# A change to a kernel

A Trainium2 kernel in raw Bass for eight cores. Each change is traced through the code before it is run; then its result is given, and at the end why.

## The inputs

From the reference program:

~~~python
D_MODEL = 2048
BATCH = 1
SEQ = 512
DEPTH = 1
CHUNK = 64
Q_BLOCK = 128
MIX_WIDTH = D_MODEL
RWKV_HEAD_DIM = 64
RWKV_WIDTH = MIX_WIDTH // 2
RWKV_HEADS = RWKV_WIDTH // RWKV_HEAD_DIM
DECAY_LORA = 96
ICLR_LORA = 96
GATE_LORA = 256
GN_EPS = 64e-5
QK_NOPE_DIM = 128
QK_ROPE_DIM = 64
V_HEAD_DIM = 128
MLA_WIDTH = MIX_WIDTH - RWKV_WIDTH
MLA_HEADS = MLA_WIDTH // V_HEAD_DIM
Q_LORA_RANK = 512
KV_LORA_RANK = 256
ROPE_THETA = 10000.0
D_FF = 5632
CONV_WIDTH = 3
NORM_EPS = 1e-6
N_MOD = 6
RWKV_COLS = 3 * RWKV_WIDTH + DECAY_LORA + ICLR_LORA + GATE_LORA
MLA_COLS = Q_LORA_RANK + KV_LORA_RANK + QK_ROPE_DIM
IN_COLS = RWKV_COLS + MLA_COLS
kernel_name = "hybrid_rwkv7_mla_convffn_block"
~~~

The reference program's inputs, by name, type and shape, before any split over the cores:

~~~text
x: float32 [1, 512, 2048]
c: float32 [1, 2048]
positions: int32 [1, 512]
w_mod: float32 [1, 2048, 12288]
b_mod: float32 [1, 12288]
g_pre_mix: float32 [1, 2048]
w_in: float32 [1, 2048, 4352]
mu_shift: float32 [1, 3520]
w0: float32 [1, 1024]
w_decay_up: float32 [1, 96, 1024]
a0: float32 [1, 1024]
w_iclr_up: float32 [1, 96, 1024]
w_gate_up: float32 [1, 256, 1024]
k_k: float32 [1, 1024]
k_a: float32 [1, 1024]
r_k: float32 [1, 16, 64]
ln_x_g: float32 [1, 1024]
ln_x_b: float32 [1, 1024]
q_norm_g: float32 [1, 512]
w_q_up: float32 [1, 512, 1536]
kv_norm_g: float32 [1, 256]
w_kv_up: float32 [1, 256, 2048]
w_out: float32 [1, 2048, 2048]
g_post_mix: float32 [1, 2048]
g_pre_ffn: float32 [1, 2048]
w_ffn_up: float32 [1, 2048, 11264]
conv_w: float32 [1, 3, 11264]
conv_b: float32 [1, 11264]
w_ffn_down: float32 [1, 5632, 2048]
g_post_ffn: float32 [1, 2048]
~~~

## The kernel

This version passes the check below. Parts that the changes do not touch are left out, as marked.

~~~python
import math
from contextlib import ExitStack
import concourse.bass as bass
from concourse import mybir
import numpy as np
F32 = mybir.dt.float32
F32R = mybir.dt.float32r
I32 = mybir.dt.int32
ALU = mybir.AluOpType
ACT = mybir.ActivationFunctionType
AX_X = mybir.AxisListType.X
P = 128
D = 2048
T = 512
KD = D // P
CH = 64
NCH = T // CH
# ... lines 18 to 30 left out
HALO = 2
NT_OWN = CH + HALO
# ... lines 33 to 41 left out
FGROUPS = FF // T
UPU = KD // 2
DNU = T // P
# ... lines 45 to 80 left out
    con = np.zeros((P, NCON), np.float32)
    def put(name, a):
        con[:, CON[name]:CON[name] + a.shape[1]] = a
# ... lines 84 to 119 left out
        at = (nc.sbuf_base + 63) // 64 * 64
        self.h = at
        self.z = self.h + 2 * KD * T * 4
        self.con = self.z + KD * T * 4
# ... lines 124 to 128 left out
    def put(self, name, shape, dtype, offset):
        size = 4
        for n in shape[1:]:
            size *= n
        assert offset + size <= self.end, (name, offset + size - self.end)
        if dtype == F32 and offset >= self.work:
            if self.whole is None:
                self.whole = self.nc.alloc_sbuf_tensor_at("work", [P, (self.end - self.work) // 4], F32,
                                                          offset=self.work)
            start = (offset - self.work) // 4
            view = self.whole[:, start:start + size // 4]
            if len(shape) == 3:
                view = view.rearrange("p (a n) -> p a n", n=shape[2])
            if len(shape) == 4:
                view = view.rearrange("p (a b n) -> p a b n", b=shape[2], n=shape[3])
            return view, (offset + size + 63) // 64 * 64
        return self.nc.alloc_sbuf_tensor_at(name, shape, dtype, offset=offset), (offset + size + 63) // 64 * 64
def build_program(nc, d, out):
    with ExitStack() as ctx:
        mem = Mem(nc)
# ... lines 149 to 158 left out
        m["vec"], at = mem.put("vec", [P, NVEC], F32, at)
        m["mod"], at = mem.put("mod", [P, NMOD], F32, at)
        m["gs"], at = mem.put("gs", [P, 2 * KD], F32, at)
        m["omm"], at = mem.put("omm", [P, 28], F32, at)
# ... lines 163 to 167 left out
        m["persist"] = (mem.end - 3 * NPAIR * NT_OWN * 4) // 64 * 64
        at = m["persist"]
        for name in ("y_rwkv", "rwkv_gate", "rwkv_bonus"):
            m[name], at = mem.put(name, [P, NPAIR, NT_OWN], F32, at)
# ... lines 172 to 178 stand in the diff
def con(m, name, n=None):
    at = CON[name]
    return m["con"][:, at:at + (n or P)]
def vec(m, name, i=0):
    return m["vec"][:, bass.ds(i + VEC[name], 1)]
# ... lines 184 to 187 left out
def over(ap, n):
    w = ap.shape[1]
    return ap.rearrange("p (a w) -> p a w", a=1).broadcast_to([ap.shape[0], n, w])
# ... lines 191 to 199 left out
def rotary_angles(dve, m, s, pos, ang, turns, rest):
# ... lines 201 to 226 left out
    step(dve.tensor_tensor(ang[:], ang[:], rest[:], ALU.add))
# ... lines 228 to 234 left out
SHARE = {"start": 10, "first": 8, "second": 3, "solve": 4, "solved": 5, "chain": 3, "end": 1}
STAGE_PRODUCTS = 4 * UNIT_PRODUCTS
assert sum((SHARE["start"], 5 * SHARE["first"], 5 * SHARE["second"], SHARE["solve"], SHARE["solved"],
            (NCH - 1) * SHARE["chain"], SHARE["end"])) == STAGE_PRODUCTS
# ... lines 239 to 242 left out
def stage_mix(nc, mem, m, d):
    NL = len(LEVELS)
    names = ("con", "c_loaded", "vecs", "valid", "kept", "set", "sig", "silu", "squared", "summed", "root", "rstd",
             "pos", "ang", "sin_in", "sin_out", "consts", "z_scaled", "gs", "made", "masked", "hi", "h_lo",
             "mod_summed", "hi_ready", "lo_ready", "unit_used",
             "own", "scaled", "lat", "gd_turned", "latg", "lat_ready", "latg_ready", "kv",
# ... lines 249 to 255 stand in the diff
            s[f"x_loaded{j}"] = nc.alloc_semaphore(f"mx_x_loaded{j}")
        for j in range(MSLOTS):
# ... lines 258 to 261 left out
        def chunks(ap):
            return ap.rearrange("p (c t) -> p c t", t=CH)
        z, bank = m["z"], m["bank"]
        Kc, Bc, Ac, X, XT, tq = (chunks(z[:, n, :]) for n in range(6))
        low = [z[:, 6 + n, :].rearrange("p (a n) -> p a n", a=4) for n in range(2)]
        sw, L, a, t1, kk, k, t2, v_odd = (z[:, 8 + n, :] for n in range(8))
        y_out, gate, bonus = m["y_rwkv"], m["rwkv_gate"], m["rwkv_bonus"]
        Kt, at = mem.put("mx_Kt", [P, NCH, CH], F32, mem.work)
        Bt, at = mem.put("mx_Bt", [P, NCH, CH], F32, at)
        Vt, at = mem.put("mx_Vt", [P, NCH, CH], F32, at)
        AW, at = mem.put("mx_AW", [P, NCH, P], F32, at)
        MT, at = mem.put("mx_MT", [P, NCH, CH], F32, at)
        AkT, at = mem.put("mx_AkT", [P, NCH, CH], F32, at)
        TU, at = mem.put("mx_TU", [P, NCH, P], F32, at)
        GT, at = mem.put("mx_GT", [P, NCH, CH], F32, at)
# ... lines 277 to 289 stand in the diff
        own, at = mem.put("mx_own", [P, OWN_COLS], F32, at)
        silu, at = mem.put("mx_silu", [P, D], F32, at)
        buf, at = mem.put("mx_mods", [P, MSLOTS, D], F32, at)
        assert at <= m["persist"], at - m["persist"]
        v = (v_even[:], v_odd)
        pos, at = mem.put("mx_pos", [P, T], I32, mem.work)
        ang, at = mem.put("mx_ang", [P, T], F32, at)
        turns, at = mem.put("mx_turns", [P, T], F32, at)
        rest, at = mem.put("mx_rest", [P, T], F32, at)
        tables, at = mem.put("mx_tables", [P, 2, T], F32, at)
        tmp, at = mem.put("mx_h", [P, 4, T], F32, at)
        sq, at = mem.put("mx_sq", [P, 2, T], F32, at)
        rstd, at = mem.put("mx_rstd", [P, T], F32, at)
        valid, at = mem.put("mx_valid", [P, T], F32, at)
        row_c = tmp.rearrange("p a n -> p (a n)")
        HALF = (slice(0, CH), slice(CH, P))
# ... lines 306 to 315 stand in the diff
            c = VEC[name] - VEC["w0"] + p
            return m["half"][:, c:c + 1]
        def omm(c):
# ... lines 319 to 324 stand in the diff
            return d["pieces"][u] if u < PIECES else d["w_in"][u - PIECES]
        def unit_width(u):
            return PIECE if u < PIECES else UNIT
        @blk.sync
        def _(sp):
# ... lines 330 to 347 left out
            sp.dma_start(row_c, d["c_row"].broadcast_to([P, D])).then_inc(s["c_loaded"], 16)
            sp.dma_start(m["vec"][:], d["vec"]).then_inc(s["vecs"], 16)
# ... lines 350 to 377 left out
            for p in range(NPAIR):
                mods = list(range(2 * KD + p * PAIR_MODS + MSLOTS, min(2 * KD + (p + 1) * PAIR_MODS + MSLOTS, MODS)))
                units = [stage_unit(p + 3, j) for j in range(4)]
                after = (2, 4, 5)
                if p == NPAIR - 1:
                    units = list(range(stage_unit(LAST_STAGE, 4), UNITS_IN))
                    after = (1, 3, 3)
# ... lines 385 to 410 left out
        def _(act):
            def round_unit(u):
# ... lines 413 to 416 left out
                act.activation(m["w_hi"][:, u % 2, 0:w], m["w_raw"][:, u % 2, 0:w], ACT.Copy).then_inc(s["hi_ready"], 1)
# ... lines 418 to 424 left out
            def rounded(n):
                act.wait_ge(s["masked"], n + 1)
                act.activation(m["h_hi"][:, n, :], tmp[:, n % 4, :], ACT.Copy).then_inc(s["hi"], 1)
            def squared_keys(q):
                act.wait_ge(s["kv"], 2 * q + 1)
# ... lines 430 to 436 stand in the diff
            def norm_root(q):
                act.wait_ge(s["ss"], q + 1)
# ... lines 439 to 444 left out
            def exponents(q):
                act.wait_ge(s["scan_x"], q + 1)
                if q:
                    act.wait_ge(s["rt"], q)
                act.activation(e_in[:], L[:, LAST], ACT.Exp, scale=-DECAY_C).then_inc(s["e_in"], 1)
                act.activation(dCs[:, q % 2, :], chunks(L)[:, :, CH - 1], ACT.Exp, scale=-DECAY_C).then_inc(s["e_in"], 1)
                act.activation(t1, t1, ACT.Exp, scale=-DECAY_C).then_inc(s["e_ex"], 1)
                act.wait_ge(s["e_in"], 2 * q + 2)
# ... lines 453 to 464 left out
            act.activation(m["unit"][:], con(m, "ident"), ACT.Copy).then_inc(s["consts"], 1)
            act.activation(chunks(m["eyes"][:]), over(con(m, "eye", CH), NCH), ACT.Copy).then_inc(s["consts"], 1)
# ... lines 467 to 484 left out
            for n in range(4):
                act.activation(own[:, n * OCOLS:(n + 1) * OCOLS], bank[3 + n][:, 0:OCOLS], ACT.Copy).then_inc(s["own"], 1)
# ... lines 487 to 490 left out
            act.wait_ge(s["latg"], 2)
            act.activation(latg[:], latg[:], ACT.Sigmoid).then_inc(s["latg_ready"], 1)
# ... lines 493 to 500 left out
            def pair(p):
                q = p + 1
                ahead = q < NPAIR
                def level(l):
                    if l < NL - 1:
                        act.wait_ge(s["xp"], p * (NL - 1) + l + 1)
                        act.activation(X, chunks(b_x[:]), ACT.Copy).then_inc(s["xe"], 1)
                    act.wait_ge(s["xtp"], p * NL + l + 1)
                    act.activation(XT, chunks(b_xt[:]), ACT.Copy).then_inc(s["xte"], 1)
                def turned(n, dst):
                    act.wait_ge(s["tr"], p * 5 + n + 1)
                    act.activation(dst, chunks(b_y[:]), ACT.Copy).then_inc(s["tre"], 1)
                if ahead:
                    squared_keys(q)
                    decay_tanh(q)
                    gate_kept(q)
                level(0)
                turned(0, Vt[:])
# ... lines 519 to 522 left out
                turned(1, AW[:, :, 0:CH])
                round_unit(stage_unit(p + 2, 2))
                level(2)
                turned(2, Kt[:])
# ... lines 527 to 529 left out
                turned(3, Bt[:])
# ... lines 531 to 533 left out
                turned(4, AW[:, :, CH:P])
                level(4)
                if not ahead:
                    round_unit(stage_unit(LAST_STAGE, 5))
                act.wait_ge(s["tu"], 2 * p + 1)
                act.activation(TU[:, 0:4, :], four(b_t[:]), ACT.Copy).then_inc(s["tu_a"], 1)
# ... lines 540 to 546 stand in the diff
                        round_unit(stage_unit(p + 3, 0))
# ... lines 548 to 554 stand in the diff
            for p in range(NPAIR):
                pair(p)
        @blk.vector
        def _(dve):
            scaled = [0]
            def shifted(dst, src, c, name):
                n = dst.shape[1]
                scaled[0] += 1
                dve.tensor_scalar(dst, src, omm(c), None, ALU.mult).then_inc(s["scaled"], 1)
# ... lines 564 to 569 stand in the diff
                dve.tensor_tensor_reduce(buf[:, u % MSLOTS, :], buf[:, u % MSLOTS, :], silu[:], 1.0,
                                         vec(m, "b_mod", c), ALU.mult, ALU.add,
                                         accum_out=m["mod"][:, c:c + 1]).then_inc(s["mod_summed"], 1)
# ... lines 573 to 579 left out
            def keys(f):
# ... lines 581 to 583 left out
                if f < KV_STAGES:
                    shifted(k, b_k[:], 8 + f, "kv")
                else:
                    dve.tensor_copy(z[:, (12, 14)[f - KV_STAGES], :], b_k[:]).then_inc(s["lat_kept"], 1)
            def values(f):
                dve.wait_ge(s["unit_used"], stage_unit(f, 3) + 1 if f else PIECES)
                if f < KV_STAGES:
                    if f >= 2:
                        dve.wait_ge(s["tr"], 5 * (f - 2) + 1)
                        dve.wait_ge(s["bonus"], f - 1)
                    shifted(v[f % 2], b_v[:], 16 + f, "kv")
                else:
# ... lines 596 to 602 stand in the diff
                dve.wait_ge(s["norm_root"], q + 1)
                dve.reciprocal(norms[:], norms[:]).then_inc(s["norm"], 1)
            def decay_sums(q):
                dve.wait_ge(s["sw_in"], q + 1)
                dve.tensor_scalar(sw, sw, 0.5, 0.5, ALU.mult, ALU.add).then_inc(s["sw"], 1)
                dve.wait_ge(s["sw"], q + 1)
                dve.tensor_tensor_scan(L, con(m, "reset", T), sw, 0.0, ALU.mult, ALU.add).then_inc(s["L"], 1)
                dve.wait_ge(s["L"], q + 1)
                dve.tensor_tensor(t1, L, sw, ALU.subtract).then_inc(s["scan_x"], 1)
            def normed_keys(q):
                dve.wait_ge(s["spread"], q + 1)
                dve.scalar_tensor_tensor(out=kk, in0=k, scalar=vec(m, "k_k", q), in1=b_wide[:], op0=ALU.mult,
                                         op1=ALU.mult).then_inc(s["kk"], 1)
            def kept_keys(q):
                dve.wait_ge(s["a_in"], q + 1)
                dve.tensor_scalar(t2, a, -1.0, half_bias("k_a", q), ALU.add, ALU.mult).then_inc(s["t2"], 1)
                dve.wait_ge(s["t2"], q + 1)
                dve.wait_ge(s["kk"], q + 1)
                dve.scalar_tensor_tensor(out=k, in0=t2, scalar=1.0, in1=k, op0=ALU.add, op1=ALU.mult).then_inc(s["k2"], 1)
# ... lines 622 to 628 stand in the diff
            def a_tile(q):
                dve.wait_ge(s["e_ex"], q + 1)
                if q:
                    dve.wait_ge(s["tr"], 5 * (q - 1) + 2)
                dve.scalar_tensor_tensor(out=Ac, in0=chunks(kk), scalar=-1.0, in1=chunks(t1), op0=ALU.mult,
                                         op1=ALU.mult).then_inc(s["ac"], 1)
            def k_tile(q):
                dve.wait_ge(s["e_inv"], q + 1)
                if q:
                    dve.wait_ge(s["tr"], 5 * (q - 1) + 3)
                dve.tensor_tensor(Kc, chunks(k), chunks(L), ALU.mult).then_inc(s["kc"], 1)
            def b_tile(q):
                dve.wait_ge(s["b"], q + 1)
                if q:
                    dve.wait_ge(s["tr"], 5 * (q - 1) + 4)
# ... lines 644 to 650 stand in the diff
            dve.memset(m["eps"][:, 0:1], EPS)
            dve.memset(m["eps"][:, 1:2], GN_EPS)
# ... lines 653 to 658 left out
            dve.tensor_scalar(m["omm"][:], m["vec"][:, VEC["mu"]:VEC["mu"] + 28], -1.0, 1.0, ALU.mult, ALU.add)
            dve.tensor_scalar(m["half"][:], m["vec"][:, VEC["w0"]:VEC["w0"] + 4 * NPAIR], 0.5, None,
# ... lines 661 to 663 left out
            for n in range(KD):
# ... lines 665 to 667 left out
                dve.scalar_tensor_tensor(out=m["gs"][:, n:n + 1], in0=m["mod"][:, KD + n:KD + n + 1], scalar=1.0,
                                         in1=vec(m, "g_pre_mix", n), op0=ALU.add, op1=ALU.mult).then_inc(s["gs"], 1)
# ... lines 670 to 682 left out
            shifted(lat2[:], bank[7][:], 26, "lat")
            shifted(lat3[:], bank[0][:], 27, "lat")
# ... lines 685 to 691 stand in the diff
            inverse_norm(0)
            decay_sums(0)
# ... lines 694 to 703 left out
            values(1)
            def pair(p):
# ... lines 706 to 708 left out
                def after(name, i=0, n=1):
                    dve.wait_ge(s[name], p * n + (i + 1))
                def level(l):
# ... lines 712 to 732 stand in the diff
                sum_mod(next(mods))
                level(1)
# ... lines 735 to 752 left out
                after("tu", 1, 2)
                dve.tensor_copy(TU[:, 4:NCH, :], four(b_x[:])).then_inc(s["tu_d"], 1)
# ... lines 755 to 764 stand in the diff
                    own_bonus(q)
                sum_mod(next(mods))
# ... lines 767 to 769 left out
                if p + 2 < LAST_STAGE:
                    values(p + 2)
# ... lines 772 to 774 left out
            dve.tensor_copy(own[:, 0:T], b_v[:]).then_inc(s["q_kept"], 1)
            dve.wait_ge(s["q_turned"], 1)
# ... lines 777 to 789 stand in the diff
            def piece(n, i):
                u = 2 * n + i
                pe.wait_ge(s["lo_ready"], u + 1)
                for part in range(3):
                    w, h = split(part)
                    first, last = n == 0 and part == 0, n == KD - 1 and part == 2
                    for j in range(2):
                        pe.matmul(bank[3 + 2 * i + j][:, 0:OCOLS], h[:, n, OWN], w[:, u % 2, j * OCOLS:(j + 1) * OCOLS],
                                  start=first, stop=last)
                    for j in range(2):
                        at_ = 2 * OCOLS + j * P
                        mm = pe.matmul((b_wide, b_small, b_k, b_v)[2 * i + j][:], w[:, u % 2, at_:at_ + P], h[:, n, :],
                                       start=first, stop=last)
                mm.then_inc(s["unit_used"], 1)
            def product(f, x):
# ... lines 805 to 811 left out
                if x % (2 * UNIT_PRODUCTS) == 0:
                    if f < LAST_STAGE:
                        pe.wait_ge(s["kv"], 2 * (f - 1) + 1 + x // (2 * UNIT_PRODUCTS))
                    else:
                        pe.wait_ge(s["lat_kept"], 1 + x // (2 * UNIT_PRODUCTS))
# ... lines 817 to 832 left out
            def small(q):
# ... lines 834 to 839 left out
                for b in range(T // P):
                    at_ = SS_AT.start + 2 * b
# ... lines 842 to 855 left out
            def rk_sum(q):
                pe.wait_ge(s["rk"], q + 1)
                pe.matmul(b_small[:, RK_AT], con(m, "heads"), rkp[:], start=True, stop=True).then_inc(s["rk_sum"], 1)
# ... lines 859 to 893 left out
            def pair(p):
# ... lines 895 to 901 left out
                def after(name, i=0, n=1):
                    pe.wait_ge(s[name], p * n + (i + 1))
# ... lines 904 to 941 stand in the diff
                fill("start")
# ... lines 943 to 977 stand in the diff
                fill("second")
# ... lines 979 to 1013 stand in the diff
                pair(p)
            pe.wait_ge(s["q_kept"], 1)
            for n in range(4):
                mm = pe.transpose(b_small[:, n * P:(n + 1) * P], own[:, n * P:(n + 1) * P], con(m, "ident"))
            mm.then_inc(s["q_turned"], 1)
# ... lines 1019 to 1033 left out
def stage_attention(nc, mem, m, d):
    NT, NH = LATQ + LATKV + 1, 8
# ... lines 1036 to 1039 left out
    with nc.cleanup_on_exit(), ExitStack() as ctx:
        s = {n: nc.alloc_semaphore("at_" + n) for n in names}
        k, at = mem.put("at_k", [P, NH, T], F32, mem.h)
        v, at = mem.put("at_v", [P, T // P, NH * P], F32, at)
        wq, at = mem.put("at_wq", [P, LATQ, 12 * P], F32, at)
        q, at = mem.put("at_q", [P, NH, QB], F32, at)
        qh, at = mem.put("at_qh", [P, NH, QB], F32, at)
        wk, at = mem.put("at_wk", [P, LATKV, NH * P], F32, mem.ring)
        wv, at = mem.put("at_wv", [P, LATKV, NH * P], F32, at)
        tables, at = mem.put("at_tables", [P, 2, T], F32, at)
        rot, at = mem.put("at_rot", [P, 2, T], F32, at)
        sq, _ = mem.put("at_sq", [P, NT - 1, T], F32, mem.h)
        rstd, _ = mem.put("at_rstd", [P, 2, T], F32, mem.h + NH * T * 4)
        pr, at = mem.put("at_pr", [P, 2, T], F32, mem.h + 2 * NH * T * 4)
        pt, at = mem.put("at_pt", [P, 2, T], F32, at)
        qr, at = mem.put("at_qr", [P, 4 * QB], F32, at)
        m["y_mla"], _ = mem.put("y_mla", [P, NH, NT_OWN], F32, mem.ring + 4 * NH * P * 4)
        z, bank, y_mla = m["z"], m["bank"], m["y_mla"]
        late = z[:, KD - 1, :]
        GN = (slice(0, NPAIR // 2), slice(NPAIR // 2, NPAIR))
        y, gate, bonus = m["y_rwkv"], m["rwkv_gate"], m["rwkv_bonus"]
# ... lines 1061 to 1068 left out
        HALF = (slice(0, CH), slice(CH, P))
        OWN = slice(Q0, T)
        PROJ = (3, 4, 5, 7)
# ... lines 1072 to 1075 left out
        def four(ap):
            return ap.rearrange("p (a n) -> p a n", n=P)
# ... lines 1078 to 1181 left out
        def _(act):
# ... lines 1183 to 1198 left out
            dst = [k[:, h, :] for h in range(NH)] + [q[:, 0:4, :], q[:, 4:8, :], qr[:]]
            dst += [v[:, t, half * T:(half + 1) * T] for t in range(T // P) for half in range(2)]
            for n in range(NPROJ):
                act.wait_ge(s["proj"], n + 1)
                src = bank[PROJ[n % 4]][:]
                act.activation(dst[n], four(src) if NH <= n < NH + 2 else src, ACT.Copy).then_inc(s["evac"], 1)
# ... lines 1205 to 1210 left out
            def keep_result(h):
                act.wait_ge(s["out"], h + 1)
                act.activation(y_mla[:, h, :], out_bank(h)[:, OWN0 - Q0:QB], ACT.Copy).then_inc(s["y"], 1)
# ... lines 1214 to 1216 left out
            for h in range(NH):
# ... lines 1218 to 1220 left out
                act.activation(pt[:, h % 2, :], pt_bank(h)[:], ACT.Copy).then_inc(s["pt"], 1)
# ... lines 1222 to 1227 left out
        def _(dve):
            for n in range(2):
                dve.wait_ge(s["gn_mean"], n + 1)
                dve.scalar_tensor_tensor(out=dev[:, GN[n], :], in0=gn_bank(n), scalar=-1.0 / CH, in1=y[:, GN[n], :],
                                         op0=ALU.mult, op1=ALU.add).then_inc(s["gn_dev"], 1)
# ... lines 1233 to 1245 left out
            dve.tensor_tensor(kr, rot[:, 0, :], rot[:, 1, :], ALU.add).then_inc(s["rot_k"], 1)
# ... lines 1247 to 1249 left out
            dve.tensor_tensor(four(rot[:, 0, :]), four(qr[:]), over(cos[:, OWN], 4), ALU.mult).then_inc(s["rot"], 1)
# ... lines 1251 to 1255 left out
            for x in range(2):
                dve.tensor_tensor(pairs[HALF[x], :, x, :], four(rot[:, 0, :])[HALF[x]], four(rot[:, 1, :])[HALF[x]],
                                  ALU.add).then_inc(s["rot"], 1)
# ... lines 1259 to 1261 left out
            for i, (dst, x, factor, op) in enumerate((
# ... lines 1263 to 1266 left out
                dve.tensor_tensor(dst, x, factor, op).then_inc(s["gn_scaled"], 1)
# ... lines 1268 to 1285 left out
def stage_ffn(nc, mem, m, d, out):
# ... lines 1287 to 1293 left out
    with nc.cleanup_on_exit(), ExitStack() as ctx:
        s = {n: nc.alloc_semaphore("ff_" + n) for n in names}
        gm, at = mem.put("ff_gate_m", [P, D], F32, mem.h)
        gf, at = mem.put("ff_gate_f", [P, D], F32, at)
        x1, at = mem.put("ff_x1", [P, D], F32, at)
        tmp, at = mem.put("ff_tmp", [P, D], F32, at)
        h2n, at = mem.put("ff_h2n", [P, D], F32, at)
        h2_lo, _ = mem.put("ff_h2_lo", [P, KD, N], F32R, at)
        h2, at = mem.put("ff_h2", [P, KD, N], F32, at)
        h2_hi, at = mem.put("ff_h2_hi", [P, KD, N], F32R, at)
        u, at = mem.put("ff_u", [P, 2 * T], F32, at)
        gate, at = mem.put("ff_gate", [P, 4, CH], F32, at)
        val, at = mem.put("ff_val", [P, 4, CH], F32, at)
        hid_lo, at = mem.put("ff_hid_lo", [P, 2, 4, N], F32R, at)
        hid, at = mem.put("ff_hid", [P, 2, 4, N], F32, at)
        hid_hi, at = mem.put("ff_hid_hi", [P, 2, 4, N], F32R, at)
        stat, at = mem.put("ff_stat", [P, 32], F32, at)
        inv_diagonal, at = mem.put("ff_inv_diagonal", [P, N], F32, at)
# ... lines 1312 to 1318 left out
        bank = m["bank"]
# ... lines 1320 to 1331 left out
        def wait_lo(eng, n):
            of = [i for i in range(KD, n + 1) if on_pool(i) == on_pool(n)]
            eng.wait_ge(s["w_lo_pool" if on_pool(n) else "w_lo_dve"], len(of))
# ... lines 1335 to 1345 left out
        def _(sp):
# ... lines 1347 to 1353 left out
            for i in range(NB):
                sp.wait_ge(s["x2"], i + 1)
                sp.dma_start(out[:, cols(i)], x1[HALO:N, cols(i)]).then_inc(m["stored"], 16)
# ... lines 1357 to 1364 left out
        def _(pe):
# ... lines 1366 to 1401 left out
            def down(g, units):
                pe.wait_ge(s["hid_lo"], g + 1)
                for i in units:
                    first, last = g == 0 and i == 0, g == FGROUPS - 1 and i == DNU - 1
# ... lines 1406 to 1431 left out
        def _(act):
# ... lines 1433 to 1435 left out
            def root(of, name, col):
                act.wait_ge(s["ss" + of], 1)
                act.activation(stat[0:N, col:col + 1], stat[0:N, col:col + 1], ACT.Sqrt, bias=m["eps"][0:N, 0:1],
                               scale=1.0 / D).then_inc(s["root" + of], 1)
# ... lines 1440 to 1449 left out
            def round_weights(n):
# ... lines 1451 to 1453 left out
                act.activation(w_hi[:, n % HSLOTS, :], m["stream"][SLOT_OF[n]], ACT.Copy).then_inc(s["w_hi"], 1)
            def keep_rows(g):
                act.wait_ge(s["used"], up_unit(g, UPU - 1) + 1)
                for b in range(2):
                    if g:
                        act.wait_ge(s["uturned"], 2 * (g - 1) + b + 1)
                    act.activation(u[0:N, b * T:(b + 1) * T], bank[4 + b][0:N, :], ACT.Copy).then_inc(s["u"], 1)
            def begin_conv(g):
                for b, (tile, at_, w) in enumerate(((gate, "gate_at", 0), (val, "val_at", 4))):
                    act.wait_ge(s["uturned"], 2 * g + b + 1)
                    for j in range(4):
# ... lines 1465 to 1467 left out
                        act.activation(tile[:, j, :], bank[6 + b][:, j * N + HALO:(j + 1) * N], ACT.Identity,
                                       scale=conv(n, w + 2), bias=conv(n, w + 3)).then_inc(s[at_], 1)
            def gelu(g):
                for j in range(4):
                    act.wait_ge(s["gate_c2"], 4 * g + j + 1)
                    act.activation(gate[:, j, :], gate[:, j, :], ACT.Gelu_apprx_tanh).then_inc(s["gelu"], 1)
            def round_hidden(g):
# ... lines 1475 to 1477 left out
                act.activation(hid_hi[:, g % 2], hid[:, g % 2], ACT.Copy).then_inc(s["hid_hi"], 1)
# ... lines 1479 to 1516 left out
        def _(dve):
# ... lines 1518 to 1525 left out
            c0 = 3 * KD
            def inverse(of, first, col, name):
                dve.wait_ge(s["sq" + of], NB)
                dve.tensor_reduce(stat[0:N, col:col + 1], stat[0:N, first:first + NB], AX_X,
                                  ALU.add).then_inc(s["ss" + of], 1)
                dve.wait_ge(s["root" + of], 1)
                dve.reciprocal(stat[0:N, col:col + 1], stat[0:N, col:col + 1]).then_inc(s[name], 1)
                dve.wait_ge(s[name], 1)
            def residual(col, scaled, done):
                for i in range(NB):
                    dve.wait_ge(s[scaled], i + 1)
                    dve.scalar_tensor_tensor(out=x1[0:N, cols(i)], in0=tmp[0:N, cols(i)],
                                             scalar=stat[0:N, col:col + 1], in1=x1[0:N, cols(i)], op0=ALU.mult,
                                             op1=ALU.add).then_inc(s[done], 1)
            def gated(of, gain, scaled):
                for i in range(NB):
                    dve.wait_ge(s["sq" + of], i + 1)
                    dve.tensor_tensor(tmp[0:N, cols(i)], bank[i][0:N, :], gain[0:N, cols(i)],
                                      ALU.mult).then_inc(s[scaled], 1)
# ... lines 1545 to 1552 left out
            dve.tensor_scalar(inv_diagonal[0:N, :], con(m, "ident")[0:N, 0:N], stat[0:N, 13:14], None,
                              ALU.mult).then_inc(s["h2n"], 1)
# ... lines 1555 to 1577 left out
            def convolve(g):
                for b, (tile, at_, c1, c2, w) in enumerate(((gate, "gate_at", "gate_c1", "gate_c2", 0),
                                                            (val, "val_at", "val_c1", "val_c2", 4))):
                    for j in range(4):
                        n = g * 4 + j
                        src = bank[6 + b]
# ... lines 1584 to 1616 left out
def kernel(**inputs):
# ... lines 1618 to 1630 left out
    mu = a["mu_shift"][0]
    pad = zeros(D, 32)
    first = [np.concatenate([w[:, lo[0]:lo[1]], pad, w[:, lo[1]:lo[2]], pad], 1),
# ... lines 1634 to 1672 left out
    for core in range(CORES):
# ... lines 1674 to 1692 left out
~~~

## The check

Each version is built for the chip and then run in the instruction-level simulator with its race detector on. The run must end, and the outputs must be finite and agree with the reference within bounds. A version can fail by a data race, a semaphore race, a deadlock, NaN or inf, wrong values, a read of memory that it has not written, or a refusal by the build. The simulator fills memory that was never written with NaN and refuses most reads of bytes that still belong to an earlier tile. The race detector takes semaphore waits and drains, with what follows from them, as order. Queue order serves between TensorE's matmuls and transposes, except in the row-tile case below; on another engine it does not order a compute instruction's write after an earlier compute instruction's read, whatever the distance. It also counts as data races, when nothing orders them, two engines on one PSUM bank and 32-partition quadrant, reads included; two matmuls from different row tiles of one tiling mode into one bank and quadrant; and two Pool instructions in which different Q7 cores both read or both write the same 16 partitions, the cores being counted from each operand's start partition. A wait on an engine's compute instruction covers its earlier compute instructions. Most reads of SBUF or PSUM bytes last written under another tensor's name are refused, padding included.

## Change 1, to the kernel above

~~~diff
--- before.py
+++ after.py
@@ -172,7 +172,8 @@
         early, _ = mem.put("stream", [P, EARLY_SLOTS, SUNIT], F32, mem.work)
         late, _ = mem.put("stream_late", [P, SLOTS - EARLY_SLOTS, SUNIT], F32, mem.ring)
         m["stream"] = [early[:, n, :] for n in range(EARLY_SLOTS)] + [late[:, n, :] for n in range(SLOTS - EARLY_SLOTS)]
-        m["bank"] = [ctx.enter_context(nc.psum_tensor(f"bank{b}", [P, T], F32)) for b in range(8)]
+        m["psum"] = ctx.enter_context(nc.psum_tensor("banks", [P, 8 * T], F32))
+        m["bank"] = [m["psum"][:, b * T:(b + 1) * T] for b in range(8)]
         stage_mix(nc, mem, m, d)
         stage_attention(nc, mem, m, d)
         stage_ffn(nc, mem, m, d, out)
@@ -249,7 +250,7 @@
              "sq", "small_in", "gate_kept", "r", "norm", "decay_in", "sw_in", "sw", "L", "scan_x", "iclr_in", "a_in",
              "spread", "ss", "norm_root", "kk", "t2", "k2", "rk", "rk_sum", "b", "e_in", "e_ex", "e_inv", "rt", "ac", "kc", "bc", "bonus",
              "prod", "mt", "xtm", "xm", "x0", "xt0", "ak", "rbk", "tp", "t", "xp", "xtp", "xe", "xte", "tr", "tre",
-             "tu", "tu_a", "tu_d", "gt", "g", "r2", "hp", "st", "yp", "y", "q_kept", "q_turned", "lat_kept")
+             "tu", "tu_a", "tu_d", "gt", "g", "r2", "kv_in", "hp", "st", "y_in", "yp", "y", "q_kept", "q_turned", "lat_kept")
     with nc.cleanup_on_exit(), ExitStack() as ctx:
         s = {n: nc.alloc_semaphore("mx_" + n) for n in names}
         for j in range(4):
@@ -277,13 +278,13 @@
         S, at = mem.put("mx_S", [P, NCH, CH], F32, at)
         lat2, at = mem.put("mx_lat2", [P, T], F32, at)
         lat3, at = mem.put("mx_lat3", [P, T], F32, at)
-        latg, at = mem.put("mx_latg", [P, 2, P], F32, at)
+        latg, at = mem.put("mx_latg", [P, 2, NT_OWN], F32, at)
         v_even, at = mem.put("mx_v_even", [P, T], F32, at)
-        RB, at = mem.put("mx_RB", [P, 2, NT_OWN], F32, at)
+        RB, at = mem.put("mx_RB", [P, 4, CH], F32, at)
         R, at = mem.put("mx_R", [P, 2, NT_OWN], F32, at)
         Rp, at = mem.put("mx_Rp", [P, NT_OWN], F32, at)
         rkp = Rp
-        r, at = mem.put("mx_r", [P, P], F32, at)
+        r, at = mem.put("mx_r", [P, NT_OWN], F32, at)
         e_in, at = mem.put("mx_e_in", [P, NT_OWN], F32, at)
         dCs, at = mem.put("mx_dC", [P, 2, NCH], F32, at)
         norms, at = mem.put("mx_norms", [P, T // P * 2], F32, at)
@@ -306,10 +307,18 @@
         OWN = slice(Q0, T)
         LAST = slice(OWN0, T)
         IN_OWN = slice(OWN0 - Q0, QB)
+        IN_LAST = {NCH - 2: slice(0, HALO), NCH - 1: slice(HALO, NT_OWN)}
         OCOLS = OWN_COLS // 4
         b_small, b_k, b_v, b_t, b_x, b_xt, b_y, b_wide = (bank[n] for n in range(8))
-        R_AT, GATE_AT, SS_AT, RK_AT = slice(0, P), slice(P, 2 * P), slice(2 * P, 2 * P + 8), slice(272, 272 + NT_OWN)
+        R_AT, GATE_AT, SS_AT, RK_AT = slice(0, P), slice(P, P + NT_OWN), slice(2 * P, 2 * P + 8), slice(272, 272 + NT_OWN)
         blk = ctx.enter_context(nc.Block())
+        def of_heads(first, at_, width=CH):
+            both = m["psum"][:, first * T:(first + 2) * T].rearrange("p (g n) -> p g n", g=2)[:, :, at_:at_ + 4 * CH]
+            return both.rearrange("p g (j t) -> p j g t", t=CH)[:, :, :, 0:width]
+        def by_head(tile):
+            return tile.rearrange("p (j g) t -> p j g t", g=2)
+        def head_masks(name):
+            return con(m, name, CH).rearrange("p (a b w) -> p a b w", a=1, b=1).broadcast_to([P, NCH // 2, 2, CH])
         def four(b):
             return b.rearrange("p (c t) -> p c t", t=P)
         def half_bias(name, p):
@@ -319,6 +328,8 @@
             return m["omm"][:, c:c + 1]
         def stage_unit(f, j):
             return PIECES + 4 * (f - 1) + j
+        def of_chunk(c, g):
+            return 2 * (c // 2) + g
         def mod_col(u):
             return u % 2 * KD + u // 2 if u < 2 * KD else u
         def unit_source(u):
@@ -430,7 +441,7 @@
                 act.activation(t2, k, ACT.Square, scale=vec(m, "k_k", q)).then_inc(s["sq"], 1)
             def gate_kept(q):
                 act.wait_ge(s["small_in"], q + 1)
-                act.activation(gate[:, q, :], b_small[:, GATE_AT][:, IN_OWN], ACT.Copy).then_inc(s["gate_kept"], 1)
+                act.activation(gate[:, q, :], b_small[:, GATE_AT], ACT.Copy).then_inc(s["gate_kept"], 1)
             def decay_tanh(q):
                 act.wait_ge(s["decay_in"], q + 1)
                 act.activation(sw, b_wide[:], ACT.Tanh, bias=half_bias("w0", q), scale=0.5).then_inc(s["sw_in"], 1)
@@ -540,7 +551,10 @@
                 if not ahead:
                     round_unit(stage_unit(LAST_STAGE, 6))
                 for c in range(NCH - 1):
-                    act.wait_ge(s["hp"], p * (NCH - 1) + c + 1)
+                    if c:
+                        act.wait_ge(s["hp"], p * (NCH - 2) + c)
+                    else:
+                        act.wait_ge(s["kv_in"], p * (NCH - 1) + 1)
                     src = (b_y if c % 2 == 0 else b_t)[:, 0:CH]
                     act.activation(S[:, c + 1, :], src, ACT.Copy, scale=dCs[:, p % 2, c:c + 1]).then_inc(s["st"], 1)
                     if ahead and c == 2:
@@ -548,7 +562,8 @@
                     if not ahead and c in (0, 2, 4):
                         round_unit(stage_unit(LAST_STAGE, 7 + c // 2))
                 act.wait_ge(s["yp"], p + 1)
-                act.activation(y_out[:, p, :], b_x[:, 0:NT_OWN], ACT.Copy).then_inc(s["y"], 1)
+                for of, b in zip(IN_LAST.values(), (b_x, b_xt)):
+                    act.activation(y_out[:, p, of], b[:, of], ACT.Copy).then_inc(s["y"], 1)
                 if ahead:
                     round_unit(stage_unit(p + 3, 1))
             act.wait_ge(s["kept"], 16)
@@ -564,6 +579,12 @@
                 dve.wait_ge(s["scaled"], scaled[0])
                 dve.scalar_tensor_tensor(out=dst[:, 1:n], in0=src[:, 0:n - 1], scalar=vec(m, "mu", c), in1=dst[:, 1:n],
                                          op0=ALU.mult, op1=ALU.add).then_inc(s[name], 1)
+            def shifted_last(dst, src, c, name):
+                scaled[0] += 1
+                dve.tensor_scalar(dst, src[:, IN_OWN], omm(c), None, ALU.mult).then_inc(s["scaled"], 1)
+                dve.wait_ge(s["scaled"], scaled[0])
+                dve.scalar_tensor_tensor(out=dst, in0=src[:, IN_OWN.start - 1:IN_OWN.stop - 1], scalar=vec(m, "mu", c),
+                                         in1=dst, op0=ALU.mult, op1=ALU.add).then_inc(s[name], 1)
             def sum_mod(u):
                 c = mod_col(u)
                 dve.wait_ge(s[f"mod_landed{u % MSLOTS}"], 16 * (u // MSLOTS + 1))
@@ -596,7 +617,7 @@
                     dve.tensor_copy(z[:, 13, :], b_v[:]).then_inc(s["lat_kept"], 1)
             def own_r(q):
                 dve.wait_ge(s["gate_kept"], q + 1)
-                shifted(r[:], b_small[:, R_AT], q, "r")
+                shifted_last(r[:], b_small[:, R_AT], q, "r")
             def norm(q):
                 dve.tensor_scalar(norms[:], b_small[:, SS_AT], 1e-24, None, ALU.max).then_inc(s["ss"], 1)
             def inverse_norm(q):
@@ -622,7 +643,7 @@
             def own_rk(q):
                 dve.wait_ge(s["k2"], q + 1)
                 dve.wait_ge(s["r"], q + 1)
-                dve.scalar_tensor_tensor(out=rkp[:], in0=r[:, IN_OWN], scalar=vec(m, "r_k", q), in1=k[:, LAST],
+                dve.scalar_tensor_tensor(out=rkp[:], in0=r[:], scalar=vec(m, "r_k", q), in1=k[:, LAST],
                                          op0=ALU.mult, op1=ALU.mult).then_inc(s["rk"], 1)
             def learned(q):
                 dve.scalar_tensor_tensor(out=a, in0=a, scalar=1.0, in1=kk, op0=ALU.add, op1=ALU.mult).then_inc(s["b"], 1)
@@ -644,7 +665,7 @@
                 dve.scalar_tensor_tensor(out=Bc, in0=chunks(a), scalar=0.5, in1=chunks(L), op0=ALU.mult,
                                          op1=ALU.mult).then_inc(s["bc"], 1)
             def r_tile(q):
-                dve.tensor_tensor(R[:, q % 2, :], r[:, IN_OWN], e_in[:], ALU.mult).then_inc(s["rt"], 1)
+                dve.tensor_tensor(R[:, q % 2, :], r[:], e_in[:], ALU.mult).then_inc(s["rt"], 1)
             def own_bonus(q):
                 dve.wait_ge(s["rk_sum"], q + 1)
                 dve.tensor_tensor(bonus[:, q, :], b_small[:, RK_AT], v[q % 2][:, LAST], ALU.mult).then_inc(s["bonus"], 1)
@@ -685,7 +706,7 @@
             keys(0)
             dve.wait_ge(s["gd_turned"], 1)
             for n in range(2):
-                shifted(latg[:, n, :], bank[3][:, n * P:(n + 1) * P], 24 + n, "latg")
+                shifted_last(latg[:, n, :], bank[3][:, n * P:(n + 1) * P], 24 + n, "latg")
             values(0)
             own_r(0)
             norm(0)
@@ -712,21 +733,21 @@
                     after("tp", l, NL)
                     dve.tensor_tensor(tq, chunks(b_t[:]), over(con(m, f"m{LEVELS[l]}", CH), NCH),
                                       ALU.mult).then_inc(s["t"], 1)
-                after("prod", 0, 4)
-                dve.tensor_tensor(MT[:], chunks(b_t[:]), over(con(m, "below", CH), NCH), ALU.mult).then_inc(s["mt"], 1)
-                dve.tensor_tensor(XT, chunks(b_t[:]), over(con(m, "m1t", CH), NCH), ALU.mult).then_inc(s["xtm"], 1)
                 after("prod", 1, 4)
-                dve.tensor_tensor(X, chunks(b_xt[:]), over(con(m, "m1", CH), NCH), ALU.mult).then_inc(s["xm"], 1)
+                dve.tensor_tensor(by_head(MT[:]), of_heads(3, 0), head_masks("below"), ALU.mult).then_inc(s["mt"], 1)
+                dve.tensor_tensor(by_head(XT), of_heads(3, 0), head_masks("m1t"), ALU.mult).then_inc(s["xtm"], 1)
+                dve.tensor_tensor(by_head(X), of_heads(3, 4 * CH), head_masks("m1"), ALU.mult).then_inc(s["xm"], 1)
                 after("xm")
                 dve.tensor_tensor(X, X, over(con(m, "eye", CH), NCH), ALU.add).then_inc(s["x0"], 1)
                 after("xtm")
                 dve.tensor_tensor(XT, XT, over(con(m, "eye", CH), NCH), ALU.add).then_inc(s["xt0"], 1)
-                after("prod", 2, 4)
-                dve.tensor_tensor(AkT[:], chunks(b_x[:]), over(con(m, "below", CH), NCH), ALU.mult).then_inc(s["ak"], 1)
+                after("prod", 3, 4)
+                dve.tensor_tensor(by_head(AkT[:]), of_heads(5, 0), head_masks("below"), ALU.mult).then_inc(s["ak"], 1)
+                for h, width, of in ((HALF[0], HALO, slice(0, HALO)), (HALF[1], CH, slice(HALO, NT_OWN))):
+                    for g, b in enumerate((b_xt, b_y)):
+                        dve.tensor_tensor(RB[h, 2 * g:2 * g + 2, 0:width], chunks(b[:])[h, 4:6, 0:width],
+                                          over(con(m, "upto", NT_OWN)[h, of], 2), ALU.mult).then_inc(s["rbk"], 1)
                 level(0)
-                after("prod", 3, 4)
-                dve.tensor_tensor(RB[:], b_y[:, 0:2 * NT_OWN].rearrange("p (x t) -> p x t", x=2),
-                                  over(con(m, "upto", NT_OWN), 2), ALU.mult).then_inc(s["rbk"], 1)
                 if ahead:
                     own_r(q)
                     norm(q)
@@ -755,10 +776,12 @@
                 if ahead:
                     k_tile(q)
                 after("gt")
-                dve.tensor_tensor(GT[:, 1:NCH - 1, :], chunks(b_xt[:])[:, 1:NCH - 1, :], over(con(m, "eye", CH), NCH - 2),
-                                  ALU.add).then_inc(s["g"], 1)
-                for at_, of in ((slice(0, HALO), slice(0, HALO)), (slice(HALO, NT_OWN), slice(T - CH, T))):
-                    dve.tensor_tensor(Rp[:, at_], R[:, p % 2, at_], b_xt[:, of], ALU.add).then_inc(s["r2"], 1)
+                for odd, b in enumerate((b_xt, b_x)):
+                    dve.tensor_tensor(GT[:, 2 - odd:NCH - 1:2, :], chunks(b[:])[:, 1 - odd:4 - odd, :],
+                                      over(con(m, "eye", CH), 3), ALU.add).then_inc(s["g"], 1)
+                for (c, of), b in zip(IN_LAST.items(), (b_xt, b_x)):
+                    dve.tensor_tensor(Rp[:, of], R[:, p % 2, of], b[:, 4 * CH:4 * CH + of.stop - of.start],
+                                      ALU.add).then_inc(s["r2"], 1)
                 if ahead:
                     b_tile(q)
                     r_tile(q)
@@ -777,13 +800,26 @@
             dve.tensor_copy(z[:, 8:12, OWN], four(b_small[:])).then_inc(s["lat_kept"], 1)
         @blk.tensor
         def _(pe):
-            def by_head(out, lhsT, rhs, start, stop):
-                for h in HALF:
-                    mm = pe.matmul(out[h], lhsT[h], rhs[h], start=start, stop=stop)
+            def crossed(c):
+                return (c, 0), (c + 1, 1), (c, 1), (c + 1, 0)
+            def by_tokens(b, lhsT, rhs, start=True):
+                for c0 in range(0, NCH, 2):
+                    for at_, (c, g) in enumerate(crossed(c0)):
+                        h, n = HALF[c % 2], of_chunk(c, g)
+                        mm = pe.matmul(b[h, n * CH:(n + 1) * CH], lhsT[h, n, :], rhs[h, n, :], start=start,
+                                       stop=start or c0 == NCH - 2 and at_ > 1)
                 return mm
-            def each(b, lhsT, rhs, start=True):
-                for c in range(NCH):
-                    mm = by_head(b[:, c * CH:(c + 1) * CH], lhsT[:, c, :], rhs(c), start, start or c == NCH - 1)
+            def of_channels(banks, at_, lhsT, rhs):
+                for c0 in range(0, NCH, 2):
+                    for c, g in crossed(c0):
+                        n = at_ + c // 2 * CH
+                        mm = pe.matmul(banks[g][HALF[c % 2], n:n + CH], lhsT[HALF[g], c, :], rhs[HALF[g], c, :],
+                                       start=True, stop=True)
+                return mm
+            def to_channels(out, lhsT, rhs, c, start, stop):
+                for g in range(2):
+                    h, n = HALF[c % 2], of_chunk(c, g)
+                    mm = pe.matmul(out[HALF[g]], lhsT[h, n, :], rhs(h, n), start=start, stop=stop)
                 return mm
             def split(part):
                 return ((m["w_hi"], m["h_hi"]), (m["w_hi"], m["h_lo"]), (m["w_lo"], m["h_hi"]))[part]
@@ -904,38 +940,41 @@
                 def turn(n, tile):
                     if n:
                         after("tre", n - 1, 5)
-                    each(b_y, tile, lambda c: con(m, "eye", CH)).then_inc(s["tr"], 1)
+                    for j in range(T // P):
+                        mm = pe.transpose(b_y[:, j * P:(j + 1) * P], tile[:, j * P:(j + 1) * P], con(m, "ident"))
+                    mm.then_inc(s["tr"], 1)
                 def begin(l):
                     pe.matmul(b_t[:], m["unit"][:], m["eyes"][:], start=True, stop=False)
                     if l:
                         after("xe", l - 1, NL - 1)
                     else:
                         after("x0")
-                    each(b_t, MT, lambda c: X[:, c, :], False).then_inc(s["tp"], 1)
+                    by_tokens(b_t, MT, X, False).then_inc(s["tp"], 1)
                 def finish(l):
                     if l:
                         after("xte", l - 1, NL)
                     else:
                         after("xt0")
-                        after("ak")
+                        after("rbk", 3, 4)
                     after("t", l, NL)
                     if l < NL - 1:
-                        each(b_x, XT, lambda c: tq[:, c, :]).then_inc(s["xp"], 1)
-                    each(b_xt, tq, lambda c: XT[:, c, :]).then_inc(s["xtp"], 1)
+                        by_tokens(b_x, XT, tq).then_inc(s["xp"], 1)
+                    by_tokens(b_xt, tq, XT).then_inc(s["xtp"], 1)
                 after("ac")
                 after("bc")
                 after("kc")
                 after("rt")
                 if p:
-                    pe.wait_ge(s["y"], p)
+                    pe.wait_ge(s["y"], 2 * p)
                     pe.wait_ge(s["r2"], 2 * p)
-                each(b_t, Bc, lambda c: Ac[:, c, :]).then_inc(s["prod"], 1)
-                each(b_xt, Ac, lambda c: Bc[:, c, :]).then_inc(s["prod"], 1)
-                each(b_x, Kc, lambda c: Ac[:, c, :]).then_inc(s["prod"], 1)
+                of_channels((b_t, b_x), 0, Bc, Ac).then_inc(s["prod"], 1)
+                of_channels((b_t, b_x), 4 * CH, Ac, Bc).then_inc(s["prod"], 1)
+                of_channels((b_xt, b_y), 0, Kc, Ac).then_inc(s["prod"], 1)
                 for n, tile in enumerate((Bc, Kc)):
-                    for c, of in ((NCH - 2, slice(0, HALO)), (NCH - 1, slice(HALO, NT_OWN))):
-                        out_ = b_y[:, n * NT_OWN + of.start:n * NT_OWN + of.stop]
-                        mm = by_head(out_, tile[:, c, :], R[:, p % 2, of], True, True)
+                    for c, g in crossed(NCH - 2):
+                        of, at_ = IN_LAST[c], (4 + n) * CH
+                        mm = pe.matmul((b_xt, b_y)[g][HALF[c % 2], at_:at_ + of.stop - of.start], tile[HALF[g], c, :],
+                                       R[HALF[g], p % 2, of], start=True, stop=True)
                 mm.then_inc(s["prod"], 1)
                 if ahead:
                     decay(q)
@@ -943,35 +982,35 @@
                 if ahead:
                     small(q)
                 after("xtm")
+                after("xm")
                 begin(0)
                 fill("first")
                 finish(0)
-                after("rbk")
-                turn(0, chunks(v[p % 2]))
+                turn(0, v[p % 2])
                 if ahead:
                     iclr(q)
                 fill("second")
                 begin(1)
                 fill("first")
-                turn(1, Ac)
+                turn(1, z[:, 2, :])
                 finish(1)
                 if ahead:
                     spread(q)
                 fill("second")
                 begin(2)
                 fill("first")
-                turn(2, Kc)
+                turn(2, z[:, 0, :])
                 finish(2)
                 fill("second")
                 begin(3)
                 fill("first")
-                turn(3, Bc)
+                turn(3, z[:, 1, :])
                 finish(3)
                 fill("second")
                 begin(4)
                 fill("first")
                 after("tre", 3, 5)
-                each(b_y, AkT, lambda c: Vt[:, c, :]).then_inc(s["tr"], 1)
+                by_tokens(b_y, AkT, Vt).then_inc(s["tr"], 1)
                 finish(4)
                 if ahead:
                     rk_sum(q)
@@ -979,35 +1018,50 @@
                 fill("solve")
                 after("xte", NL - 1, NL)
                 after("tre", 4, 5)
-                for n, b in enumerate((b_t, b_x)):
-                    for c in range(4 * n, 4 * n + 4):
-                        mm = by_head(four(b[:])[:, c - 4 * n, :], XT[:, c, :], AW[:, c, :], True, True)
+                for i, b in enumerate((b_t, b_x)):
+                    for c0 in (4 * i, 4 * i + 2):
+                        for c, g in crossed(c0):
+                            h, n = HALF[c % 2], of_chunk(c, g)
+                            mm = pe.matmul(four(b[:])[h, n - 4 * i, :], XT[h, n, :], AW[h, n, :], start=True, stop=True)
                     mm.then_inc(s["tu"], 1)
                 fill("solved")
                 after("tu_a")
                 after("tu_d")
-                for c in range(1, NCH - 1):
-                    by_head(b_xt[:, c * CH:(c + 1) * CH], TU[:, c, 0:CH], Bt[:, c, :], True, True)
-                by_head(b_xt[:, 0:HALO], TU[:, NCH - 2, 0:CH], RB[:, 0, 0:HALO], True, True)
-                by_head(b_xt[:, T - CH:T], TU[:, NCH - 1, 0:CH], RB[:, 0, HALO:NT_OWN], True, True)\
-                    .then_inc(s["gt"], 1)
+                for c0 in range(1, NCH - 1, 2):
+                    for c, g in crossed(c0):
+                        h, n = HALF[c % 2], of_chunk(c, g)
+                        pe.matmul((b_xt, b_x)[c % 2][HALF[g], c // 2 * CH:(c // 2 + 1) * CH], TU[h, n, 0:CH], Bt[h, n, :],
+                                  start=True, stop=True)
+                for c, g in crossed(NCH - 2):
+                    h, n = HALF[c % 2], of_chunk(c, g)
+                    w = IN_LAST[c].stop - IN_LAST[c].start
+                    mm = pe.matmul((b_xt, b_x)[c % 2][HALF[g], 4 * CH:4 * CH + w], TU[h, n, 0:CH], RB[h, 2 * g, 0:w], start=True, stop=True)
+                mm.then_inc(s["gt"], 1)
                 for c in range(NCH - 1):
-                    h = (b_y if c % 2 == 0 else b_t)[:, 0:CH]
-                    by_head(h, Kt[:, c, :], Vt[:, c, :], True, False)
-                    mm = by_head(h, Bt[:, c, :], TU[:, c, CH:P], False, c == 0)
+                    out_ = (b_y if c % 2 == 0 else b_t)[:, 0:CH]
+                    to_channels(out_, Kt, lambda h, n: Vt[h, n, :], c, True, False)
+                    mm = to_channels(out_, Bt, lambda h, n: TU[h, n, CH:P], c, False, c == 0)
+                    mm.then_inc(s["kv_in"], 1)
                     if c:
                         if c == 1:
-                            after("g")
+                            after("g", 1, 2)
+                        after("kv_in", c, NCH - 1)
                         after("st", c - 1, NCH - 1)
-                        mm = by_head(h, GT[:, c, :], S[:, c, :], False, True)
-                    mm.then_inc(s["hp"], 1)
+                        for h in HALF:
+                            mm = pe.matmul(out_[h], GT[h, c, :], S[h, c, :], start=False, stop=True)
+                        mm.then_inc(s["hp"], 1)
                     fill("chain")
                 after("r2", 1, 2)
-                for c, of in ((NCH - 2, slice(0, HALO)), (NCH - 1, slice(HALO, NT_OWN))):
-                    by_head(b_x[:, of], Vt[:, c, :], RB[:, 1, of], True, False)
-                    by_head(b_x[:, of], TU[:, c, CH:P], RB[:, 0, of], False, False)
+                for c, of in IN_LAST.items():
+                    w, out_ = of.stop - of.start, (b_x, b_xt)[c % 2][:, of]
+                    to_channels(out_, Vt, lambda h, n: RB[h, 2 * (n % 2) + 1, 0:w], c, True, False)
+                    to_channels(out_, TU[:, :, CH:P], lambda h, n: RB[h, 2 * (n % 2), 0:w], c, False, False)\
+                        .then_inc(s["y_in"], 1)
+                for c, of in IN_LAST.items():
+                    after("y_in", c - (NCH - 2), 2)
                     after("st", c - 1, NCH - 1)
-                    mm = by_head(b_x[:, of], S[:, c, :], Rp[:, of], False, True)
+                    for h in HALF:
+                        mm = pe.matmul((b_x, b_xt)[c % 2][h, of], S[h, c, :], Rp[h, of], start=False, stop=True)
                 mm.then_inc(s["yp"], 1)
                 fill("end")
             for p in range(NPAIR):
~~~

### Trace

1. Hunks in order.
   - Eight PSUM tensors become one `banks` tensor [P, 4096]; `m["bank"][b]` is its 512-column view.
   - Semaphores `kv_in` and `y_in` are added.
   - `latg` goes to [P,2,66], `RB` to [P,4,64], `r` to [P,66].
   - New helpers are `IN_LAST`, `of_heads`, `by_head`, `head_masks` and `of_chunk`. `GATE_AT` shrinks to 128:194.
   - ACT: `gate_kept` reads 66 columns. The chain waits on `kv_in` at c=0 and `hp` afterwards. The `y` copy is split over b_x and b_xt.
   - DVE: `shifted_last` is added. Masks read two banks at once. `rbk` becomes four increments and `g` two; the `r2` sources move.
   - PE: `crossed`, `by_tokens`, `of_channels` and `to_channels` replace `by_head`/`each`. Turns become 128x128 transposes. The waits on `rbk`, `xm`, `y`, `g`, `kv_in` and `y_in` change.

2. PSUM and space. Bank b starts at column b*512, or byte b*2048, so each view is exactly one bank and the total is 16 KiB, all of PSUM. In SBUF, `RB` grows 528 to 1024 bytes, `latg` falls 1024 to 528 and `r` falls 512 to 264, so the region shrinks.

3. Narrow r and latg. With T=512, Q0=384 and OWN0=446, `IN_OWN` is 62:128. `shifted_last` takes src 62:128 and src 61:127, the same elements that the old slice `r[:, IN_OWN]` held. One `scaled` and one `name` increment are kept, and the in-place second step waits on `scaled`. `R_AT` is 0:128, `GATE_AT` 128:194, `SS_AT` 256:264 and `RK_AT` 272:338, so none overlap. The matmuls in `small` are left out; 66 columns of `latg` match 66 of `GATE_AT`. Is `r` overwritten while read? `own_r(q)` follows DVE's `prod` wait of pair p, and PE passed `rt` of p before those products, so the earlier reads are done.

4. Products, layout. For `of_channels((b_t, b_x), 0, Bc, Ac)`, chunk c and head g land in bank g, partition half c%2, column c//2*64. `of_heads(3, 0)` spans banks 3 and 4 (b_t, b_x) as [p, j, g, t]; `by_head` puts this at n=2j+g, which is `of_chunk(c, g)`. Example: c=5, g=1 gives b_x, half 1, column 128; j=2, n=5; `of_chunk(5,1)`=5. The second product sits at columns 256:512 and feeds X with `m1`, as the old Ac/Bc product did. AkT comes from banks 5 and 6 with `of_heads(5, 0)`. Each operation has one PSUM input and one SBUF mask, with three free dimensions. Reading several banks in one instruction is allowed on trn2 by the Trainium skill's "Advanced Engine Details and Errata".

5. RB. PE writes `(b_xt, b_y)[g]` at (4+n)*64, n=0 for Bc and n=1 for Kc, half c%2. Widths are 2 for c=6 and 64 for c=7. DVE copies `[h, 4:6, 0:width]` to `RB[h, 2g:2g+2]`, half 0 with `upto` 0:2 and half 1 with 2:66. Later reads are `RB[h, 2*g, 0:w]` for B and `2*(n % 2) + 1` for K, with n%2=g. Could half 0 columns 2:64 be read unwritten? Only w=2 is used there, so no.

6. Row tiles in the products. A 64-row operand makes HALF[g] the row tile. The Trainium skill's "PSUM — Partial Sum Buffer" says two row tiles of one mode may not write one bank and quadrant together. Here bank g receives only row tile g, in all four groups. The crossing order (6,0), (7,1), (6,1), (7,0) does not change that. Before pair p, PE waits `y` >= 2p and has already waited `st` for c=6, so earlier writers of banks 3 to 6 are separated.

7. Products to solve. Does the `unit` matmul into b_t meet DVE reads? MT and XT read b_t before `xtm`; X reads it before `xm`; PE now waits for both. `finish(0)` writes b_x and b_xt: b_x was last read before `xm`, b_xt before `rbk` 4p+4, and `after("rbk", 3, 4)` stands first. `turn(0)` into b_y follows the same wait. DVE reaches `rbk` before `level(0)` and needs only `prod`, so no cycle arises. `by_tokens` uses row half = output half, and the `xm`/`rbk` waits order it after the crossed products. With start=False its stops fall at at_=2 and 3 of c0=6, covering both halves.

8. Turns. A transpose of block j sends tokens of chunks 2j and 2j+1 to the two halves and channels to columns j*128+g*64, which is `of_chunk`*64. `z[:, 2, :]`, `z[:, 0, :]` and `z[:, 1, :]` are Ac, Kc and Bc, in the old order. Each gives one `tr`; with `by_tokens(b_y, AkT, Vt)` that makes five per pair. The fp32 output is uncast.

9. TU. i=0 has n 0..3 in b_t and i=1 has n 4..7 in b_x, matching the copies to `TU[:, 0:4]` and `TU[:, 4:NCH]`. The row half equals the output half.

10. GT. c=1,3,5 go to b_x columns 0,64,128 by row tile 1; c=2,4,6 go to b_xt columns 64,128,192 by row tile 0. DVE: odd=0 reads chunks 1:4 into GT 2,4,6; odd=1 reads chunks 0:3 into GT 1,3,5. The last two write columns 256:258 of b_xt and 256:320 of b_x, as `Rp` reads them. Could row tile 1 into b_x half 0 meet TU's row tile 0? `after("tu_d")` separates them, and `xte` does so for b_xt. `g` totals 2p+2 and PE waits exactly that.

11. Chain. At c, row tile c%2 writes both halves; the GT term then uses row tile h into half h. Does c=1 collide in b_t half 0? `kv_in` is incremented seven times a pair; `after("kv_in", 1, 7)` is 7p+2, the increment of c=1's last Bt matmul, so that is complete. c=3 waits for 7p+4 and c=6 for 7p+7, both exact. c=2 returns to b_y after c=1 waited `st` of c=0; c=4 returns after c=3 waited `st` of c=2. The latter covers the GT matmuls by `hp`. At c=0, ACT waits `kv_in` 7p+1. For c=1..6 it waits `hp` 6p+c, and six increments are made.
   Bits: K's g=0 and g=1 starts clear separate halves, then B and GT add. At c=1, b_t half 1 likewise.

12. y. c=6 uses b_x 0:2 and c=7 uses b_xt 2:66. Would c=7's start clear c=6's open sum? It is in another bank, so no. `r2` 2p+2 ends the DVE reads and orders the earlier GT row tiles. `y_in` reaches 2p+1 and then 2p+2, each waited before the S term changes row tile. ACT waits `yp` and reads exactly those slices; two `y` increments match `pe.wait_ge(s["y"], 2 * p)`. Any wait on `y` in left-out lines cannot be checked.

13. Weighing. Layouts, masks and counts agree, and each change of row tile in a bank and quadrant has a completed wait before it. The riskiest new access is the GT term accumulating over `to_channels` output in the same bank and quadrant; `after("kv_in", c, NCH - 1)` closes it, with `y_in` doing the same in the y phase. What remains open is builder acceptance of the one-piece PSUM tensor and four-dimensional masks, plus the lines left out. The forecast is a pass.

Verdict before the run: it passes the check (chance of passing: 84 in 100).

### Result

The version passed the check. It also gave the right result on a Trainium2 chip.

## Why change 1 passed

A near version failed with a data race:

~~~text
PsumBankConflict: PSUM bank conflict (core 0): DVE READ(banks) and the earlier PE WRITE(banks) both use PSUM bank 3, partitions 0-31, and nothing orders them: the earlier instruction is PE instruction #545 and engine DVE is only synchronized with PE instructions through #532.
Prior Instruction I-3139 :  PE Matmult out=[dt.float32@banks_set+1984:[[4096, 64], [1, 64]]] in=[dt.float32@z_54_set+896:[[8192, 64], [1, 64]], dt.float32@z_54_set+1408:[[8192, 64], [1, 64]]] start_tensor_calc=True stop_tensor_calc=True tile_size=(64, 64) tile_position=(0, 0) 
[cut]
~~~

From that version to this one:

~~~diff
--- before.py
+++ after.py
@@ -734,8 +734,7 @@
                     dve.tensor_tensor(tq, chunks(b_t[:]), over(con(m, f"m{LEVELS[l]}", CH), NCH),
                                       ALU.mult).then_inc(s["t"], 1)
-                after("prod", 0, 4)
+                after("prod", 1, 4)
                 dve.tensor_tensor(by_head(MT[:]), of_heads(3, 0), head_masks("below"), ALU.mult).then_inc(s["mt"], 1)
                 dve.tensor_tensor(by_head(XT), of_heads(3, 0), head_masks("m1t"), ALU.mult).then_inc(s["xtm"], 1)
-                after("prod", 1, 4)
                 dve.tensor_tensor(by_head(X), of_heads(3, 4 * CH), head_masks("m1"), ALU.mult).then_inc(s["xm"], 1)
                 after("xm")
@@ -743,7 +742,6 @@
                 after("xtm")
                 dve.tensor_tensor(XT, XT, over(con(m, "eye", CH), NCH), ALU.add).then_inc(s["xt0"], 1)
-                after("prod", 2, 4)
+                after("prod", 3, 4)
                 dve.tensor_tensor(by_head(AkT[:]), of_heads(5, 0), head_masks("below"), ALU.mult).then_inc(s["ak"], 1)
-                after("prod", 3, 4)
                 for h, width, of in ((HALF[0], HALO, slice(0, HALO)), (HALF[1], CH, slice(HALO, NT_OWN))):
                     for g, b in enumerate((b_xt, b_y)):
@@ -807,8 +805,8 @@
             def by_tokens(b, lhsT, rhs, start=True):
                 for c0 in range(0, NCH, 2):
-                    for c, g in crossed(c0):
+                    for at_, (c, g) in enumerate(crossed(c0)):
                         h, n = HALF[c % 2], of_chunk(c, g)
                         mm = pe.matmul(b[h, n * CH:(n + 1) * CH], lhsT[h, n, :], rhs[h, n, :], start=start,
-                                       stop=start or c0 == NCH - 2)
+                                       stop=start or c0 == NCH - 2 and at_ > 1)
                 return mm
             def of_channels(banks, at_, lhsT, rhs):
~~~

The easiest place to break is the DVE masking of PE's products. `of_channels((b_t, b_x), 0, Bc, Ac)` and `of_channels((b_t, b_x), 4 * CH, Ac, Bc)` write different columns of the same two banks. `by_head(MT[:])` and `by_head(XT)` need only the first product, but they read banks that the second still writes.

The near version waited `after("prod", 0, 4)` there. Its message names a PE matmul into `banks` column 1984, which is bank 3 column 448: the second product, chunk 6, head 0, from Ac and Bc at `tile_position=(0, 0)`. The message gives no DVE instruction, but its counts do: #545 is the thirteenth of the second product's sixteen matmuls, so #532 is the last of the first product. DVE had waited only for the first product, and its only reads of bank 3 between the two `prod` waits are the MT and XT masks.

The rule is in the check and in the Trainium skill's "PSUM — Partial Sum Buffer": two engines may not use one bank and 32-partition quadrant unordered, even at disjoint columns. `after("prod", 1, 4)` now covers both products. `after("prod", 3, 4)` does the same for banks 5 and 6, where the fourth group writes beside `AkT`'s source; that pair's failure is not run.

In the other direction PE waits `xtm`, `xm` and `rbk` before rewriting the banks. Row tiles stay legal in the products because bank choice follows g, and within the chain and the y phase because `kv_in`, `st` and `y_in` are waited before a bank and quadrant changes row tile. The changed `stop` condition is not tied to the message.

The trace in hindsight. The forecast was right. Steps 6, 7, 10, 11 and 12 carry it: row tiles per bank, PE's waits before rewriting, and the recounted values 7p+2, 7p+7 and 2p+2. The gap is step 4, which checks the mask layout but never tests `after("prod", 1, 4)` or `after("prod", 3, 4)` against the products that share those banks, the very place where the near version failed. Step 13 therefore names another access as the riskiest. The result settles the doubts about the one-piece PSUM tensor, the four-dimensional masks and any left-out wait on `y`. Steps 3 and 12 met left-out lines and said so.

To carry over. When several matmul groups are packed into different columns of one PSUM bank, check that each reader on another engine waits for the last group writing that bank and quadrant that does not itself wait for the reader, not only for the group whose values it reads.
